# A change to a kernel

A Trainium2 kernel in raw Bass for eight cores. Each change is traced through the code before it is run; then its result is given, and at the end why.

## The inputs

From the reference program:

~~~python
D_MODEL = 1024
BATCH = 16
SEQ = 2048
DEPTH = 1
DEC_BATCH = 128
DEC_SEQ = 8
PAST_LEN = 16384
PAGE_SIZE = 128
N_HEADS = 8
QK_NOPE = 64
QK_ROPE = 32
QK_HEAD = QK_NOPE + QK_ROPE
V_HEAD = 64
Q_LORA = 384
KV_LORA = 256
ROPE_THETA = 10000.0
ATTN_SCALE = QK_HEAD ** -0.5
Q_BLOCK = 128
CONV_DIM = 512
CONV_WIDTH = 3
D_FF = int(math.ceil(8 * D_MODEL / 3 / 256)) * 256
ALPHA = (2.0 * DEPTH) ** 0.25
BETA = (8.0 * DEPTH) ** -0.25
LN_EPS = 1e-5
RMS_EPS = 1e-6
SPLITS = [Q_LORA, Q_LORA + KV_LORA, Q_LORA + KV_LORA + QK_ROPE, Q_LORA + KV_LORA + QK_ROPE + 3 * CONV_DIM]
N_IN = SPLITS[-1] + 2 * D_MODEL
def setup_inputs(seed: int = 0) -> dict:
    key = jax.random.key(seed)
    ks = jax.random.split(key, 32)
    n_pages = PAST_LEN // PAGE_SIZE
    n_pool = -(-5 * DEC_BATCH * n_pages // 4)
    L = DEPTH
    def nrm(k, shape, scale):
        return jax.random.normal(k, shape, jnp.float32) * scale
    page_table = jax.random.permutation(ks[5], n_pool)[:DEC_BATCH * n_pages].reshape(DEC_BATCH, n_pages).astype(jnp.int32)
    return {
        'x_prompt': nrm(ks[0], (BATCH, SEQ, D_MODEL), 1.0),
        'x_sample': nrm(ks[1], (DEC_BATCH, DEC_SEQ, D_MODEL), 1.0),
        'cache_kv_latent': nrm(ks[2], (L, n_pool, PAGE_SIZE, KV_LORA), 1.0),
        'cache_k_rope': nrm(ks[3], (L, n_pool, PAGE_SIZE, QK_ROPE), 1.0),
        'state_conv': nrm(ks[4], (L, DEC_BATCH, CONV_WIDTH - 1, CONV_DIM), 1.0),
        'page_table': page_table,
        'c_prompt': nrm(ks[6], (BATCH, D_MODEL), 1.0),
        'c_sample': nrm(ks[7], (DEC_BATCH, D_MODEL), 1.0),
        'w_ada': nrm(ks[8], (L, D_MODEL, 6 * D_MODEL), 0.5 * D_MODEL ** -0.5),
        'b_ada': nrm(ks[9], (L, 6 * D_MODEL), 0.01),
        'w_in': nrm(ks[10], (L, D_MODEL, N_IN), D_MODEL ** -0.5),
        'q_norm_g': 1.0 + nrm(ks[11], (L, Q_LORA), 0.01),
        'kv_norm_g': 1.0 + nrm(ks[12], (L, KV_LORA), 0.01),
        'w_uq': nrm(ks[13], (L, Q_LORA, N_HEADS * QK_HEAD), Q_LORA ** -0.5),
        'w_ukv': nrm(ks[14], (L, KV_LORA, N_HEADS, QK_NOPE + V_HEAD), KV_LORA ** -0.5),
        'w_oa': nrm(ks[15], (L, N_HEADS * V_HEAD, D_MODEL), BETA * (N_HEADS * V_HEAD) ** -0.5),
        'conv_w': nrm(ks[16], (L, CONV_WIDTH, CONV_DIM), CONV_WIDTH ** -0.5),
        'w_oc': nrm(ks[17], (L, CONV_DIM, D_MODEL), BETA * CONV_DIM ** -0.5),
        'w_o': nrm(ks[18], (L, D_MODEL, D_MODEL), BETA * D_MODEL ** -0.5),
        'ln1_g': 1.0 + nrm(ks[19], (L, D_MODEL), 0.01),
        'ln1_b': nrm(ks[20], (L, D_MODEL), 0.01),
        'w_ff1': nrm(ks[21], (L, D_MODEL, D_FF), D_MODEL ** -0.5),
        'w_ff3': nrm(ks[22], (L, D_MODEL, D_FF), D_MODEL ** -0.5),
        'w_ff2': nrm(ks[23], (L, D_FF, D_MODEL), BETA * D_FF ** -0.5),
        'ln2_g': 1.0 + nrm(ks[24], (L, D_MODEL), 0.01),
        'ln2_b': nrm(ks[25], (L, D_MODEL), 0.01),
    }
~~~

## The kernel

This version passes the check below. Parts that the changes do not touch are left out, as marked.

~~~python
import numpy as np
import ml_dtypes
from contextlib import ExitStack
import concourse.bass as bass
import concourse.mybir as mybir
from concourse.bass_utils import run_bass_kernel_spmd
F32 = mybir.dt.float32
BF16 = mybir.dt.bfloat16
I32 = mybir.dt.int32
AF = mybir.ActivationFunctionType
ALU = mybir.AluOpType
AX = mybir.AxisListType
D = 1024
NH = 8
QKN, QKR, QKH, VH = 64, 32, 96, 64
QL, KVL = 384, 256
KR0 = QL + KVL
CD = 512
DFF = 2816
NIN = 4256
DEPTH = 1
ALPHA = (2.0 * DEPTH) ** 0.25
# ... lines 23 to 25 left out
PB, SB, T = 2, 16, 8
PAGE = 128
LAT = KVL + QKR
NEG = -30000.0
# ... lines 30 to 34 left out
NV = PB + SB
TS = 4
SW = 128 * TS
NFC = DFF // 128
NFG = NFC // 2
# ... lines 40 to 43 left out
def build(SEQ, NPG, NPOOL):
    NST = SEQ // SW
    NS = PB * NST
    NTS = SEQ // 128
# ... lines 48 to 57 left out
    xp = din("xp", [PB * SEQ, D]); xs = din("xs", [128, D])
# ... lines 59 to 64 left out
    qg_d = din("q_norm_g", [1, QL]); kvg_d = din("kv_norm_g", [1, KVL]); convw_d = din("conv_w", [128, 4, 3])
    lnd = [din(n, [1, D]) for n in ("ln1_g", "ln1_b", "ln2_g", "ln2_b")]
    ropep_d = din("ropep", [128, NTS, 2, QKR]); ropes_d = din("ropes", [128, 2, QKR])
    ident_d = din("ident", [128, 128], BF16); maskc_d = din("maskc", [128, 128], BF16); maskt_d = din("maskt", [128, 128], BF16)
    mnew_d = din("mnew", [128, 240], BF16); ones_d = din("ones", [2, NH * SEQ], BF16)
    yp = dout("yp", [PB * SEQ, D]); ys = dout("ys", [128, D])
    latp = dout("latp", [PB * SEQ, KVL]); krp = dout("krp", [PB * SEQ, QKR]); convp = dout("convp", [PB, 128, 4, 2])
    lats = dout("lats", [128, KVL]); krs = dout("krs", [128, QKR]); convs = dout("convs", [128, 4, SB, 2])
    hT_d = dtmp("hT_d", [NS + 1, 128, 8, SW], BF16); oT_d = dtmp("oT_d", [NS + 1, 128, 4, SW], BF16)
    qT_d = dtmp("qT_d", [NS, QKH, NH, SW], BF16); K_d = dtmp("K_d", [PB, QKH, NH, SEQ], BF16); V_d = dtmp("V_d", [PB, 128, NH, NTS * (VH + 1)], BF16)
    cbT_d = dtmp("cbT_d", [NS + 1, 128, 4, SW], BF16); h2T_d = dtmp("h2T_d", [NS + 1, 128, 8, SW], BF16)
    x1_d = dtmp("x1_d", [PB * SEQ + 128, D], F32); ada_d = dtmp("ada_d", [3, 128, 4 * D], F32)
    base = (nc.sbuf_base + 191) // 64 * 64
    mark = {"at": base}
    def sb(name, shape, dt=F32):
        off = mark["at"]
        n = 1
        for s in shape[1:]:
            n *= s
        mark["at"] = off + (n * (2 if dt == BF16 else 4) + 31) // 32 * 32
        assert mark["at"] <= nc.sbuf_usable_end, (name, mark["at"])
        return nc.alloc_sbuf_tensor_at("sb_" + name, list(shape), dt, offset=off)
# ... lines 87 to 98 stand in the diff
    mx = [sb(f"mx{i}", [128, TS, 2]) for i in range(2)]; nmx = [sb(f"nmx{i}", [128, TS]) for i in range(2)]
    nm = [sb(f"nm{i}", [128, TS, 2], BF16) for i in range(2)]; rl = [sb(f"rl{i}", [128, TS, 1]) for i in range(2)]
# ... lines 101 to 106 stand in the diff
    XT = [sb(f"XT{a}", [128, 2, TOK, 128], BF16) for a in range(2)]; XR = sb("XR", [128, 2, 2, 128], BF16)
    Ps = sb("Ps", [128, TOK * 128], BF16); PTs = sb("PTs", [128, TOK, 128], BF16)
    accs = sb("accs", [128, KVL]); olat = sb("olat", [128, KVL], BF16)
    QaT = sb("QaT", [128, 2, SB, 64], BF16); QrZ = sb("QrZ", [128, 4, SB, 64], BF16); OLT = sb("OLT", [128, 2, NH, 128], BF16)
    nTs = sb("nTs", [128, 5, 128], BF16); nbs = sb("nbs", [128, 1, KR0], BF16); krTs = sb("krTs", [32, 128], BF16); oTs = sb("oTs", [128, 4, 128], BF16)
    w_kv = sb("w_kv", [128, 2, NH * 128], BF16)
    w1_begin = mark["at"]
    mark["at"] = c_end
    wada = sb("wada", [128, 8, 2 * D], BF16); cTf = sb("cTf", [128, 8, NV]); cTs = sb("cTs", [128, 8, NV], BF16); cTexp = sb("cTexp", [128, 3, 8, 128], BF16)
    assert mark["at"] <= c_end + NXB * TOK * LAT * 2 + 8192 + 1024 + 4096
    mark["at"] = w1_begin
    w_in1 = sb("w_in1", [128, 8, GATE0], BF16); w_uq = sb("w_uq", [128, 3, NH * QKH], BF16)
    hT = [sb(f"hT{i}", [128, 8, SW], BF16) for i in range(2)]; xr = [sb(f"xr{i}", [128, SW]) for i in range(NXR)]
    Z = sb("Z", [128, TS, CONV0])
    nb_begin = mark["at"]
    nb = sb("nb", [128, TS, KR0], BF16); nT = sb("nT", [128, 5, SW], BF16)
    krt = sb("krt", [128, TS, QKR]); krb = sb("krb", [128, TS, QKR], BF16)
    rt1 = [sb(f"rt1_{i}", [128, NH, QKR]) for i in range(2)]; rt2 = [sb(f"rt2_{i}", [128, NH, QKR]) for i in range(2)]
    qb = [sb(f"qb{i}", [128, NH, QKH], BF16) for i in range(2)]; qTp = sb("qTp", [QKH, NH, SW], BF16)
    ks_begin = mark["at"]
    Kst = sb("Kst", [QKN, NH, SW], BF16); krS = sb("krS", [QKR, 1, SW], BF16)
    vs_begin = mark["at"]
# ... lines 129 to 131 left out
    cg_begin = mark["at"]
    cg = [sb(f"cg{i}", [128, SW]) for i in range(2)]; cvt = [sb(f"cvt{i}", [128, SW]) for i in range(2)]; cbT = sb("cbT", [128, 4, SW], BF16)
    p_end = mark["at"]
    mark["at"] = ks_begin
    adst = [sb(f"adst{i}", [128, D]) for i in range(2)]
    mark["at"] = u_begin
    badat = [sb(f"badat{i}", [128, D]) for i in range(2)]
    mark["at"] = vs_begin
    Us = sb("Us", [128, 4, SB, 2 + T])
    mark["at"] = nb_begin
    wukT = sb("wukT", [64, NH, KVL], BF16)
    mark["at"] = cg_begin
    junk = [sb(f"junk{i}", [128, SW], BF16) for i in range(2)]
    mark["at"] = w1_begin
    Kt = sb("Kt", [QKH + 2, NH, SEQ], BF16); V = sb("V", [128, NH, NTS, VH + 1], BF16)
    mark["at"] = max(mark["at"], w1_begin + 49408)
    qT = [sb(f"qT{i}", [QKH + 2, NH, SW], BF16) for i in range(2)]
    PTb = [sb(f"PTb{i}", [128, 2 * SW], BF16) for i in range(3)]; O = sb("O", [128, TS, NH * VH], BF16); oT = sb("oT", [128, 4, SW], BF16)
    att_end = mark["at"]
    w_g = sb("w_g", [128, 8, 2 * D], BF16); w_oa = sb("w_oa", [128, 4, D], BF16); w_oc = sb("w_oc", [128, 4, D], BF16)
    mark["at"] = c_end
    hT2 = sb("hT2", [128, 8, SW], BF16); oT2 = sb("oT2", [128, 4, SW], BF16); cb2 = sb("cb2", [128, 4, SW], BF16)
# ... lines 154 to 188 stand in the diff
    bank_out = [sem(f"bank_out{i}") for i in range(8)]
    ps_full = sem("ps_full")
    ring_at, small_at, small = [0], [0], [6, 7]
# ... lines 192 to 198 left out
    def bank_bf(*k):
        return bank(*k).bitcast(BF16)
    def dbl(*k):
        return pair[bank_of[k] // 2][:, :]
    def dbl_bf(*k):
        return pair[bank_of[k] // 2][:, :].bitcast(BF16)
    def full(*k):
        return ps_full, filled_at[k]
    def freed(*k):
        return bank_out[bank_of[k]], freed_at[k]
    const_ld, c_ld, w1_ld, wada_ld, bada_ld = (sem(n) for n in ("const_ld", "c_ld", "w1_ld", "wada_ld", "bada_ld"))
    ada_st = [sem("ada_st0"), sem("ada_st1")]; c_silu = sem("c_silu"); c_exp = sem("c_exp"); adaf_rdy = sem("adaf_rdy")
    x_ld = [sem(f"x_ld{i}") for i in range(NXR)]
    hs_rdy, h_rdy, hT_st = sem("hs_rdy"), sem("h_rdy"), sem("hT_st")
    sq_rdy, sd_rdy, rinv_rdy, nb_rdy, ckv_rdy, lat_st = (sem(n) for n in ("sq_rdy", "sd_rdy", "rinv_rdy", "nb_rdy", "ckv_rdy", "lat_st"))
    krt_rdy, krb_rdy, kr_st = sem("krt_rdy"), sem("krb_rdy"), sem("kr_st")
    qnope_rdy, qr_rdy = sem("qnope_rdy"), sem("qr_rdy")
    cg_rdy, cb_st, cvo_st, us_ld, us_rdy, cvo_rdy = (sem(n) for n in ("cg_rdy", "cb_st", "cvo_st", "us_ld", "us_rdy", "cvo_rdy"))
    k_st, v_st, q_st, q_ld = sem("k_st"), sem("v_st"), sem("q_st"), [sem("q_ld0"), sem("q_ld1")]; k_ld = [sem(f"k_ld{i}") for i in range(NH)]; v_ld = [sem(f"v_ld{i}") for i in range(NH)]
    kv_ones, qrz_zero, qrz_act, qrz_dve, eps_rdy = sem("kv_ones"), sem("qrz_zero"), sem("qrz_act"), sem("qrz_dve"), sem("eps_rdy")
    nm_rdy, pv_done, o_rdy, oT_st = sem("nm_rdy"), sem("pv_done"), sem("o_rdy"), sem("oT_st")
# ... lines 220 to 229 stand in the diff
    NCONST = 11
    def tiles(p):
        return TS if p else 1
# ... lines 233 to 236 left out
    def tiles_a(a):
        return TS if a < NS else 1
# ... lines 239 to 277 left out
    def weave(steps, third, h0, h1, n_yield):
        y, k = 0, h0
        for _ in steps:
            y += 1
            while k < h0 + (h1 - h0) * y // n_yield:
                third(k)
                k += 1
# ... lines 285 to 290 stand in the diff
            if k[0] in SMALL:
                b = small[small_at[0] % len(small)]
                small_at[0] += 1
            else:
                b = ring_at[0] % 6
                ring_at[0] += 1
            if last_out[b]:
                h.wait_ge(*last_out[b])
            n_out[b] += 1
            n_full[0] += 1
            last_out[b] = (bank_out[b], n_out[b])
            bank_of[k], filled_at[k], freed_at[k] = b, n_full[0], n_out[b]
            return bank(*k)
# ... lines 304 to 315 left out
        def filled(m):
            m.then_inc(ps_full, 1)
# ... lines 318 to 552 left out
        def sample_values(i):
# ... lines 554 to 562 left out
            if k == NU:
# ... lines 564 to 566 left out
                for kc in range(2):
                    m = h.transpose(o[:, kc * 128:(kc + 1) * 128], olat[:, kc * 128:(kc + 1) * 128], ident[:])
                filled(m)
        def sample_out():
            h.wait_ge(*freed("ol", NPAIR - 1))
            o = open1("of")
# ... lines 573 to 576 left out
            filled(m)
        def merge(a):
            n = 128 * tiles_a(a)
            h.wait_ge(a2_ld, 48 * (a + 1))
            if a == 0:
                h.wait_ge(wg_ld, 16 * 16)
            for mc in range(8):
                cc = slice(mc * 128, (mc + 1) * 128)
                o = open2("gg", a, mc)
                for g in range(2):
                    m = mm(o[:, g * 512:g * 512 + n], lambda kc: w_g[:, kc, g * D + mc * 128:g * D + (mc + 1) * 128], lambda kc: hT2[:, kc, 0:n], 8)
                filled(m)
# ... lines 589 to 602 stand in the diff
            h.wait_ge(m_rdy, 8 * (a + 1))
            for t in range(tiles_a(a)):
                o = open2("wo", a, t)
# ... lines 606 to 611 stand in the diff
            for c in range(NFC):
                if a == 0 and c % 2 == 0:
                    h.wait_ge(fw_ld[c // 2], 32)
                o = open2("ff", a, c)
                for i, w in enumerate(("f1", "f3")):
# ... lines 617 to 622 stand in the diff
            for t in range(tiles_a(a)):
                o = open2("f2", a, t)
                for c in range(2):
                    for k in range(NFC):
                        if t == 0 and c == 0:
                            h.wait_ge(*freed("ff", a, k))
                        m = h.matmul(o[:, c * 512:(c + 1) * 512], aT[:, k, t * 128:(t + 1) * 128], w_f2[:, k, c * 512:(c + 1) * 512], start=k == 0, stop=k == NFC - 1)
                filled(m)
# ... lines 631 to 633 left out
        o = open1("af")
        for mc in range(16):
            m = mm(o[:, mc * NV:(mc + 1) * NV], lambda kc: wada[:, kc, mc * 128:(mc + 1) * 128], lambda kc: cTs[:, kc, :], 8)
        filled(m)
        h.wait_ge(w1_ld, 16 * 13)
        for kc in range(2):
            open1("wuk", kc)
            o = bank_bf("wuk", kc)
            for hh in range(NH):
                m = h.transpose(o[0:QKN, hh * 128:(hh + 1) * 128], w_kv[:, kc, hh * 128:hh * 128 + QKN], ident[:])
            filled(m)
        for _ in proj(0):
# ... lines 646 to 648 left out
        for half in range(2):
            h.wait_ge(wada_ld, 16 * 8 * (half + 2))
            for v in range(3):
                for c in range(2):
                    o = open2("at", half, v, c)
                    for s in range(2):
                        c0 = c * D + s * 512
                        m = mm(o[:, s * 512:(s + 1) * 512], lambda kc: cTexp[:, v, kc, :], lambda kc: wada[:, kc, c0:c0 + 512], 8)
                    filled(m)
        def third(k):
# ... lines 659 to 661 left out
            elif k % 3 == 0:
# ... lines 663 to 670 left out
        h.wait_ge(*last_out[7])
        small.remove(7)
        weave(attention(), third, H_PROJ, N_THIRD, Y_ATT)
# ... lines 674 to 686 stand in the diff
    def act_program(h):
        past, n_up = [], {}
        def up(ins, s):
            ins.then_inc(s, 1)
            n_up[s] = n_up.get(s, 0) + 1
            past.append((s, n_up[s]))
        def out(ins, *k):
            ins.then_inc(freed(*k)[0], 1)
            past.append(freed(*k))
        def after(n=2):
            if len(past) >= n:
                h.wait_ge(*past[-n])
# ... lines 699 to 843 left out
        up(h.activation(out=cTs[:], in_=cTf[:], func=AF.Silu), c_silu)
        for _ in proj(0):
# ... lines 846 to 848 left out
        for j in range(2):
            after()
            up(h.copy(out=QrZ[32 * j:32 * j + 32, j, :, :].rearrange("p s (h t) -> p h s t", t=T), in_=qTp[QKN:QKH, :, 0:128].rearrange("p h (s t) -> p h s t", t=T)), qrz_act)
        for kc in range(8):
            modulate(1, kc)
        def third(k):
            i = k // 3
            if i + 1 < NUNIT:
                if k % 3 == 0:
                    sample_pages(i + 1)
                elif k % 3 == 2:
                    sample_weights(i + 1)
        sample_weights(0)
        weave((y for p in range(1, NS + 1) for y in proj(p)), third, 0, H_PROJ, Y_PROJ)
        weave(attention(), third, H_PROJ, N_THIRD, Y_ATT)
        def normalise(a, t):
# ... lines 865 to 898 stand in the diff
            up(h.activation(out=RB[t][:], in_=RB[t][:], func=AF.Identity, scale=lrs2[:, t:t + 1], bias=nmr2[:, t:t + 1]), xh2_rdy)
        for a in range(NS + 2):
            nt = tiles_a(a - 1) if a else 0
            for c in range(NFC):
                if c == 1 and a:
                    h.wait_ge(mv2_rdy, a)
                    after()
                    up(h.activation(out=lsd2[:, 0:nt], in_=mv2[:, 0:nt, 1], func=AF.Sqrt, bias=epsl[:, 0:1], scale=1.0), lsd2_rdy)
                if a <= NS:
                    n = 128 * tiles_a(a)
                    h.wait_ge(*full("ff", a, c))
                    if c >= 2:
                        h.wait_ge(*freed("ff", a, c - 2))
                    elif a:
# ... lines 913 to 918 stand in the diff
        past, n_up = [], {}
        def up(ins, s=dve_step):
            ins.then_inc(s, 1)
            n_up[s] = n_up.get(s, 0) + 1
            past.append((s, n_up[s]))
        def out(ins, *k):
            ins.then_inc(freed(*k)[0], 1)
            past.append(freed(*k))
        def after(n=2):
            if len(past) >= n:
                h.wait_ge(*past[-n])
        def mul(o, a, b):
            return h.tensor_tensor(out=o, in0=a, in1=b, op=ALU.mult)
        def add(o, a, b):
            return h.tensor_tensor(out=o, in0=a, in1=b, op=ALU.add)
        def copy(o, a):
            return h.tensor_copy(out=o, in_=a)
# ... lines 936 to 1207 left out
        up(h.tensor_scalar_add(out=adaF[:, 8:16, :], in0=adaF[:, 8:16, :], scalar1=1.0), adaf_rdy)
# ... lines 1209 to 1221 left out
        for _ in proj(0):
# ... lines 1223 to 1242 left out
                        out(h.scalar_tensor_tensor(out=adst[k % 2][:], in0=src, scalar=1.0, in1=badat[c][:], op0=ALU.add, op1=ALU.add), "at", half, v, c)
                    else:
                        out(add(adst[k % 2][:], src, badat[c][:]), "at", half, v, c)
        def third(k):
# ... lines 1247 to 1249 left out
            elif k % 3 == 0:
# ... lines 1251 to 1261 left out
        out(copy(oTs[:, :, :], bank("of").rearrange("p (c q) -> p c q", q=128)), "of")
        def stats(r, b, m, s):
            for i in range(2):
                after(1 if i == 0 else 2)
                up(h.bn_stats(out=b[:, i, :], in_=r[:, i * 512:(i + 1) * 512]))
            after(1)
            up(h.bn_aggr(out=m, in_=b[:].rearrange("p a b -> p (a b)")), s)
        def scale_and_shift(nt, m, sd_, rs, nm_, s):
            after()
# ... lines 1271 to 1314 stand in the diff
                if a <= NS:
                    n = 128 * tiles_a(a)
                    h.wait_ge(silu_rdy, NFC * a + c + 1)
                    if a and c == 0:
# ... lines 1319 to 1324 stand in the diff
                if c % 2 == 1 and 5 <= c < 5 + 2 * nprev:
                    t = (c - 5) // 2
                    h.wait_ge(xh2_rdy, (a - 1) * TS + t + 1)
                    h.wait_ge(ln2_ld, 32)
                    after()
                    up(mul(RB[t][:], RB[t][:], ln2[0][:]))
                    after(1)
                    up(add(RB[t][:], RB[t][:], ln2[1][:]), y_rdy)
            if a <= NS:
                for t in range(tiles_a(a)):
# ... lines 1335 to 1345 stand in the diff
        h.wait_ge(eps_rdy, 1)
        h.memset(epsl[:], LN_EPS).then_inc(eps_rdy, 1)
        h.wait_ge(eps_rdy, 2)
        h.memset(gkbc[:, KVL:LAT], 1.0).then_inc(eps_rdy, 1)
        for kc in range(8):
            h.dma_start(out=wada[:, kc, :], in_=wd["w_ada"][kc * 128:(kc + 1) * 128, 0:2 * D]).then_inc(wada_ld, 16)
# ... lines 1352 to 1360 left out
        for half in range(2):
            h.wait_ge(*(full("at", 0, 2, 1) if half else full("af")))
            for kc in range(8):
                h.dma_start(out=wada[:, kc, :], in_=wd["w_ada"][kc * 128:(kc + 1) * 128, (half + 1) * 2 * D:(half + 2) * 2 * D]).then_inc(wada_ld, 16)
# ... lines 1365 to 1374 left out
        for n in range(NPU):
            pr, g = n // NU, n % NU
            if n >= n_first and weights:
                if n == n_first:
# ... lines 1379 to 1384 left out
                    h.wait_ge(cvo_st, 16 * (PB + 1))
                weight_load()
            for a in range(2):
# ... lines 1388 to 1390 left out
                h.indirect_dma_start(out=Xb[m % NXB][:, :], out_offset=None, in_=pool_d[g][:, :],
                                     in_offset=bass.IndirectOffsetOnAxis(ap=ptT[0:NPG, 2 * pr + a:2 * pr + a + 1], axis=0)).then_inc(xb_ld[m % NXB], 16)
# ... lines 1393 to 1398 left out
        def ff_load(g):
            for n in ("f1", "f3"):
                h.dma_start(out=w_f[n, g][:], in_=wd["w_f" + n].rearrange("(k p) n -> p k n", p=128)[:, :, g * 256:(g + 1) * 256]).then_inc(fw_ld[g], 16)
        for g in range(NEARLY):
            ff_load(g)
# ... lines 1404 to 1406 left out
            if s is pool_step:
                n_step[0] += 1
                h.wait_ge(pool_step, n_step[0])
# ... lines 1410 to 1416 stand in the diff
            for t in range(tiles_a(a)):
                n = a * TS + t
                h.wait_ge(xh_rdy, n + 1)
                if n:
                    h.wait_ge(h2_rdy, n)
                step(h.tensor_tensor(out=ptmp[:], in0=R[t][:], in1=G2[:], op=ALU.mult))
# ... lines 1423 to 1433 stand in the diff
        h.dma_start(out=cTf[:], in_=cT_d).then_inc(c_ld, 16)
        for o, i in ((ident[:], ident_d), (maskc[:], maskc_d), (maskt[:], maskt_d), (mnew[:], mnew_d), (qgbc[:], qg_d.partition_broadcast(128)),
                     (gkbc[:, 0:KVL], kvg_d.partition_broadcast(128)), (convw[:], convw_d), (ropep[:], ropep_d), (ropes[:], ropes_d), (badaf[:], badaf_d), (ptT[0:NPG, :], pt_d)):
            h.dma_start(out=o, in_=i).then_inc(const_ld, 16)
        def x_load(p):
            for kc in range(8):
# ... lines 1440 to 1442 left out
                if p:
                    src = xpT[kc * 128:(kc + 1) * 128, (p - 1) * SW:p * SW]
# ... lines 1445 to 1449 left out
        for c in range(2):
            h.dma_start(out=badat[c][:], in_=bada_d[:, (2 + c) * D:(3 + c) * D].partition_broadcast(128)).then_inc(bada_ld, 16)
        for p in range(NS + 1):
            nt, n, b = tiles(p), 128 * tiles(p), (p - 1) // NST
            r0 = (p - 1) * SW
            h.wait_ge(*hs(p, 7))
            h.dma_start(out=hT_d[spill(p), :, :, 0:n], in_=hT[p % 2][:, :, 0:n]).then_inc(hT_st, 16)
# ... lines 1457 to 1461 left out
            h.dma_start(out=latp[r0:r0 + n, :].rearrange("(t q) l -> q t l", q=128) if p else lats.rearrange("(t q) l -> q t l", q=128), in_=Z[:, 0:nt, QL:KR0]).then_inc(lat_st, 16)
            if p:
# ... lines 1464 to 1466 left out
                h.dma_start(out=K_d[b, 0:QKN, :, pos:pos + SW], in_=Kst[:]).then_inc(k_st, 16)
# ... lines 1468 to 1470 left out
                for hh in range(NH):
                    h.dma_start(out=K_d[b, QKN:QKH, hh, pos:pos + SW], in_=krS[:, 0, :]).then_inc(k_st, 16)
# ... lines 1473 to 1476 left out
            h.dma_start(out=cbT_d[spill(p), :, :, 0:n], in_=cbT[:, :, 0:n]).then_inc(cb_st, 16)
# ... lines 1478 to 1480 left out
            else:
                for half in range(2):
                    if half:
                        h.wait_ge(*freed("at", 0, 2, 1))
                        for c in range(2):
                            h.dma_start(out=badat[c][:], in_=bada_d[:, (4 + c) * D:(5 + c) * D].partition_broadcast(128)).then_inc(bada_ld, 16)
                    for v in range(3):
                        for c in range(2):
                            k = half * 6 + v * 2 + c
                            h.wait_ge(*freed("at", half, v, c))
                            h.dma_start(out=ada_d[v, :, (half * 2 + c) * D:(half * 2 + c + 1) * D], in_=adst[k % 2][:]).then_inc(ada_st[k % 2], 16)
# ... lines 1492 to 1508 left out
        for p in range(1, NS + 1):
            if p < NS:
                q_load(p + 1)
            if p > 1:
                h.wait_ge(*freed("oT", p - 1))
                h.dma_start(out=oT_d[p - 2], in_=oT[:]).then_inc(oT_st, 16)
# ... lines 1515 to 1520 left out
        h.dma_start(out=oT_d[NS - 1], in_=oT[:]).then_inc(oT_st, 16)
        h.wait_ge(*freed("of"))
        h.dma_start(out=oT_d[NS, :, :, 0:128], in_=oTs[:]).then_inc(oT_st, 16)
# ... lines 1524 to 1558 stand in the diff
        h.wait_ge(h2T_st[1], 16 * (NT // 2))
        for i in range(2):
            h.dma_start(out=ln2[i][:], in_=lnd[2 + i].partition_broadcast(128)).then_inc(ln2_ld, 16)
        for a in range(NS + 2):
            if a <= NS:
# ... lines 1564 to 1570 stand in the diff
                    h.dma_start(out=x_rows(yp, a - 1, t) if a - 1 < NS else ys, in_=RB[t][:]).then_inc(y_st[t], 16)
                if a <= NS and t < tiles_a(a):
                    if a:
                        h.wait_ge(y_st[t], 16 * a)
                    h.dma_start(out=RB[t][:], in_=x_rows(x1_d, a, t)).then_inc(xb2_ld[t], 16)
            if a <= NS and (a == 0 or group_a(a) != group_a(a - 1)):
                if a:
                    h.wait_ge(mv2_rdy, a)
                h.dma_start(out=g2bc[:], in_=ada_d[group_a(a), :, 3 * D:4 * D]).then_inc(g2_ld, 16)
# ... lines 1580 to 1582 left out
    with nc.Block() as block:
        @block.tensor
        def _(h):
            pe_program(h)
        @block.scalar
        def _(h):
            act_program(h)
        @block.vector
        def _(h):
            dve_program(h)
        @block.gpsimd
        def _(h):
            pool_program(h)
        @block.sync
        def _(h):
# ... lines 1598 to 1606 left out
def run(inputs, SEQ, NPG, NPOOL, PAST):
# ... lines 1608 to 1619 left out
    common["ropes"] = f(np.tile(rope_tables(PAST + np.arange(T)), (SB, 1, 1)))
    common["ident"] = np.eye(128, dtype=np.float32).astype(ml_dtypes.bfloat16)
    mc = np.where(np.arange(128)[None, :] <= np.arange(128)[:, None], 0.0, NEG).astype(np.float32)
    common["maskc"] = mc.astype(ml_dtypes.bfloat16); common["maskt"] = f(mc.T).astype(ml_dtypes.bfloat16)
    mnew = np.full((128, 240), NEG, np.float32)
# ... lines 1625 to 1635 left out
    xp = f(inputs["x_prompt"]); xs = f(inputs["x_sample"]); ptab = f(inputs["page_table"]).astype(np.int32)
# ... lines 1637 to 1648 left out
    R = res.results
# ... lines 1650 to 1657 left out
def kernel(**inputs):
    SEQ = inputs["x_prompt"].shape[1]
# ... lines 1660 to 1662 left out
~~~

## The check

Each version is built for the chip and then run in the instruction-level simulator with its race detector on. The run must end, and the outputs must be finite and agree with the reference within bounds. A version can fail by a data race, a semaphore race, a deadlock, NaN or inf, wrong values, a read of memory that it has not written, or a refusal by the build. The simulator fills memory that was never written with NaN and refuses most reads of bytes that still belong to an earlier tile.

## Change 1, to the kernel above

~~~diff
--- before.py
+++ after.py
@@ -87,12 +87,6 @@
     def sem(name):
         return es.enter_context(nc.semaphore(name))
     ident = sb("ident", [128, 128], BF16); epsr = sb("epsr", [128, 1]); epsl = sb("epsl", [128, 1])
-    b_begin = mark["at"]
-    maskc = sb("maskc", [128, 128], BF16); maskt = sb("maskt", [128, 128], BF16); mnew = sb("mnew", [128, 240], BF16)
-    qgbc = sb("qgbc", [128, QL]); gkbc = sb("gkbc", [128, LAT]); convw = sb("convw", [128, 4, 3])
-    ropep = sb("ropep", [128, NTS, 2, QKR]); ropes = sb("ropes", [128, 2, QKR])
-    adaF = sb("adaF", [128, 16, NV]); badaf = sb("badaf", [128, 16]); ptT = sb("ptT", [128, SB], I32)
-    smalls = mark["at"]
     bst = sb("bst", [128, 2, 6]); mv = sb("mv", [128, TS, 2]); lsd = sb("lsd", [128, TS]); lrs = sb("lrs", [128, TS]); nmr = sb("nmr", [128, TS])
     bst2 = sb("bst2", [128, 2, 6]); mv2 = sb("mv2", [128, TS, 2]); lsd2 = sb("lsd2", [128, TS]); lrs2 = sb("lrs2", [128, TS]); nmr2 = sb("nmr2", [128, TS])
     ss = sb("ss", [128, 2, 4]); sd = sb("sd", [128, 2, 4]); rinv = sb("rinv", [128, 2, 4])
@@ -101,6 +95,11 @@
     smx = sb("smx", [128, 1]); sm_n = [sb(f"sm_n{i}", [128, 1]) for i in range(2)]
     sm_c = [sb(f"sm_c{i}", [128, 1]) for i in range(2)]; sm_s = [sb(f"sm_s{i}", [128, 1]) for i in range(2)]
     sm_l = sb("sm_l", [128, 1]); sm_r = sb("sm_r", [128, 1])
+    b_begin = mark["at"]
+    maskc = sb("maskc", [128, 128], BF16); maskt = sb("maskt", [128, 128], BF16); mnew = sb("mnew", [128, 240], BF16)
+    qgbc = sb("qgbc", [128, QL]); gkbc = sb("gkbc", [128, LAT]); convw = sb("convw", [128, 4, 3])
+    ropep = sb("ropep", [128, NTS, 2, QKR]); ropes = sb("ropes", [128, 2, QKR])
+    adaF = sb("adaF", [128, 16, NV]); badaf = sb("badaf", [128, 16]); ptT = sb("ptT", [128, SB], I32)
     csi = sb("csi", [128, 4, SB, 2]); cso = sb("cso", [128, 4, SB, 2]); cpo = sb("cpo", [128, 4, 2])
     c_end = mark["at"]
     Xb = [sb(f"Xb{i}", [128, TOK * LAT], BF16) for i in range(NXB)]
@@ -154,35 +153,35 @@
     mT = sb("mT", [128, 8, SW], BF16); TG = [sb(f"TG{i}", [128, 2, SW]) for i in range(2)]; tmpA = sb("tmpA", [128, 2, SW])
     w_o = sb("w_o", [128, 8, D], BF16)
     r_begin = mark["at"]
-    R = [sb(f"R{i}", [128, D]) for i in range(TS)]; tmp = sb("tmp", [128, D]); X1 = sb("X1", [128, D]); ptmp = sb("ptmp", [128, D])
+    R = [sb(f"R{i}", [128, D]) for i in range(TS)]; tmp = sb("tmp", [128, D]); ptmp = sb("ptmp", [128, D])
     h2 = [sb(f"h2_{i}", [128, D], BF16) for i in range(2)]; h2T = [sb(f"h2T{i}", [128, 8, 128], BF16) for i in range(2)]
     g1bc = sb("g1bc", [128, D]); G2 = sb("G2", [128, D]); B2 = sb("B2", [128, D]); ln1 = sb("ln1", [128, 2, D])
-    f_begin = mark["at"]
+    a2_end = mark["at"]
     NEARLY = 4
     w_f = {}
-    for g in range(NEARLY):
+    def ff_group(g):
         for n in ("f1", "f3"):
             w_f[n, g] = sb(f"w_{n}_{g}", [128, 8, 256], BF16)
-    f_end = mark["at"]
-    assert f_end <= att_end
-    mark["at"] = att_end
-    for g in range(NEARLY, NEARLY + 6):
-        for n in ("f1", "f3"):
-            w_f[n, g] = sb(f"w_{n}_{g}", [128, 8, 256], BF16)
-    mark["at"] = c_end
-    w_f2 = sb("w_f2", [128, NFC, D], BF16)
-    for n in ("f1", "f3"):
-        w_f[n, NFG - 1] = sb(f"w_{n}_{NFG - 1}", [128, 8, 256], BF16)
-    assert mark["at"] <= r_begin
-    mark["at"] = r_begin
-    h2Tb = sb("h2Tb", [128, 8, SW], BF16); aT = sb("aT", [128, NFC, SW], BF16)
-    RB = [sb(f"RB{i}", [128, D]) for i in range(TS)]; tmpB = sb("tmpB", [128, D]); SIL = [sb(f"SIL{i}", [128, SW]) for i in range(2)]
-    assert mark["at"] <= f_begin
     mark["at"] = b_begin
     g2bc = sb("g2bc", [128, D]); ln2 = [sb("ln2g", [128, D])]
-    assert mark["at"] <= smalls
-    mark["at"] = max(f_end, att_end + 49152)
-    ln2 += [sb("ln2b", [128, D])]
+    assert mark["at"] <= c_end
+    h2Tb = sb("h2Tb", [128, 8, SW], BF16); SIL = [sb(f"SIL{i}", [128, SW]) for i in range(2)]; ln1b = [sb("ln1g", [128, D])]
+    assert mark["at"] <= c_end + 16384
+    for g in range(NEARLY + 3, NFG):
+        ff_group(g)
+    RB = [sb("RB0", [128, D])]
+    assert mark["at"] <= r_begin
+    w_f2 = sb("w_f2", [128, NFC, D], BF16)
+    RB += [sb(f"RB{i}", [128, D]) for i in range(1, TS)]
+    assert mark["at"] >= a2_end
+    for g in range(NEARLY):
+        ff_group(g)
+    assert mark["at"] <= att_end
+    late = mark["at"]
+    aT = sb("aT", [128, NFC, SW], BF16)
+    for g in range(NEARLY, NEARLY + 3):
+        ff_group(g)
+    ln2 += [sb("ln2b", [128, D])]; ln1b += [sb("ln1b", [128, D])]; tmpB = sb("tmpB", [128, D])
     pair = [es.enter_context(nc.psum_tensor(f"ps_pair{i}", [128, 1024], F32)) for i in range(3)]
     one = [es.enter_context(nc.psum_tensor(f"ps_one{i}", [128, 512], F32)) for i in range(2)]
     acc = one[1]
@@ -220,10 +219,10 @@
     xb_ld = [sem(f"xb_ld{i}") for i in range(NXB)]
     s_negm, s_corr, s_ol = sem("s_negm"), sem("s_corr"), sem("s_ol")
     wg_ld, v_ones, wo_ld, ln1_ld, ada_ld, gb_rdy = (sem(n) for n in ("wg_ld", "v_ones", "wo_ld", "ln1_ld", "ada_ld", "gb_rdy"))
-    a2_ld, m_rdy, mv_rdy, lsd_rdy, nmr_rdy, xh_rdy, x1_rdy, x1_st = (sem(n) for n in ("a2_ld", "m_rdy", "mv_rdy", "lsd_rdy", "nmr_rdy", "xh_rdy", "x1_rdy", "x1_st"))
+    a2_ld, m_rdy, mv_rdy, lsd_rdy, nmr_rdy, xh_rdy, x1_st = (sem(n) for n in ("a2_ld", "m_rdy", "mv_rdy", "lsd_rdy", "nmr_rdy", "xh_rdy", "x1_st"))
     h2_rdy, h2T_st, pool_step = sem("h2_rdy"), [sem("h2T_st0"), sem("h2T_st1")], sem("pool_step")
     fw_ld = [sem(f"fw_ld{g}") for g in range(NFG)]; f2_ld = sem("f2_ld")
-    hb_ld, g2_ld, ln2_ld = sem("hb_ld"), sem("g2_ld"), sem("ln2_ld")
+    hb_ld, g2_ld, ln2_ld, ln1b_ld, g1_ld = sem("hb_ld"), sem("g2_ld"), sem("ln2_ld"), sem("ln1b_ld"), sem("g1_ld")
     silu_rdy, mv2_rdy, lsd2_rdy, nmr2_rdy, xh2_rdy, y_rdy = (sem(n) for n in ("silu_rdy", "mv2_rdy", "lsd2_rdy", "nmr2_rdy", "xh2_rdy", "y_rdy"))
     y_st = [sem(f"y_st{t}") for t in range(TS)]; xr_ld = [sem(f"xr_ld{t}") for t in range(TS)]; xb2_ld = [sem(f"xb2_ld{t}") for t in range(TS)]
     dve_step, act_step = sem("dve_step"), sem("act_step")
@@ -285,6 +284,8 @@
         assert y == n_yield and k == h1, (y, n_yield)
     def group_a(a):
         return a // NST if a < NS else PB
+    H2_LATE = {1 + 2 * t: (NS - 1, t) for t in range(TS)}
+    H2_LATE[9] = (NS, 0)
     SMALL = ("krT", "qb", "mr", "xr", "pt", "pv", "ol", "h2T")
     def pe_program(h):
         def open1(*k):
@@ -589,14 +590,15 @@
                 o = open2("yy", a, mc)
                 mm(o[:, 0:n], lambda kc: w_oa[:, kc, cc], lambda kc: oT2[:, kc, 0:n], 4)
                 filled(mm(o[:, 512:512 + n], lambda kc: w_oc[:, kc, cc], lambda kc: cb2[:, kc, 0:n], 4))
-        def h2_transposes(a):
-            for t in range(tiles_a(a)):
-                h.wait_ge(h2_rdy, a * TS + t + 1)
-                open1("h2T", a, t)
-                o = bank_bf("h2T", a, t)
-                for j in range(8):
-                    m = h.transpose(o[:, j * 128:(j + 1) * 128], h2[t % 2][:, j * 128:(j + 1) * 128], ident[:])
-                filled(m)
+                if 0 < a < NS and mc >= 5:
+                    h2_transposes(a - 1, mc - 5)
+        def h2_transposes(a, t):
+            h.wait_ge(h2_rdy, a * TS + t + 1)
+            open1("h2T", a, t)
+            o = bank_bf("h2T", a, t)
+            for j in range(8):
+                m = h.transpose(o[:, j * 128:(j + 1) * 128], h2[t % 2][:, j * 128:(j + 1) * 128], ident[:])
+            filled(m)
         def out_proj(a):
             if a == 0:
                 h.wait_ge(wo_ld, 16 * 8)
@@ -606,6 +608,8 @@
                 for c in range(2):
                     m = mm(o[:, c * 512:(c + 1) * 512], lambda kc: mT[:, kc, t * 128:(t + 1) * 128], lambda kc: w_o[:, kc, c * 512:(c + 1) * 512], 8)
                 filled(m)
+                if 0 < a < NS and t == 1:
+                    h2_transposes(a - 1, 3)
         def ffn_up(a):
             n = 128 * tiles_a(a)
             h.wait_ge(hb_ld, 16 * (a + 1))
@@ -617,6 +621,8 @@
                     wt = w_f[w, c // 2]
                     m = mm(o[:, i * 512:i * 512 + n], lambda kc: wt[:, kc, (c % 2) * 128:(c % 2) * 128 + 128], lambda kc: h2Tb[:, kc, 0:n], 8)
                 filled(m)
+                if a == 0 and c in H2_LATE:
+                    h2_transposes(*H2_LATE[c])
         def ffn_down(a):
             if a == 0:
                 h.wait_ge(f2_ld, 16 * 11)
@@ -674,13 +680,9 @@
         small.append(7)
         last_out[7] = None
         sample_out()
-        for a in range(NS + 2):
-            if a <= NS:
-                merge(a)
-            if a:
-                h2_transposes(a - 1)
-            if a <= NS:
-                out_proj(a)
+        for a in range(NS + 1):
+            merge(a)
+            out_proj(a)
         for a in range(NS + 1):
             ffn_up(a)
             ffn_down(a)
@@ -865,34 +867,36 @@
             h.wait_ge(nmr_rdy, a + 1)
             after()
             up(h.activation(out=R[t][:], in_=R[t][:], func=AF.Identity, scale=lrs[:, t:t + 1], bias=nmr[:, t:t + 1]), xh_rdy)
-        def h2_out(a):
-            for t in range(tiles_a(a)):
-                n = a * TS + t
-                h.wait_ge(*full("h2T", a, t))
-                if n >= 2:
-                    h.wait_ge(h2T_st[n % 2], 16 * (n // 2))
-                after()
-                out(h.copy(out=h2T[n % 2][:].rearrange("p k q -> p (k q)"), in_=bank_bf("h2T", a, t)), "h2T", a, t)
-        for a in range(NS + 2):
+        def h2_out(a, t):
+            n = a * TS + t
+            h.wait_ge(*full("h2T", a, t))
+            if n >= 2:
+                h.wait_ge(h2T_st[n % 2], 16 * (n // 2))
+            after()
+            out(h.copy(out=h2T[n % 2][:].rearrange("p k q -> p (k q)"), in_=bank_bf("h2T", a, t)), "h2T", a, t)
+        def deviation(a):
+            h.wait_ge(mv_rdy, a + 1)
+            after()
+            nt = tiles_a(a)
+            up(h.activation(out=lsd[:, 0:nt], in_=mv[:, 0:nt, 1], func=AF.Sqrt, bias=epsl[:, 0:1], scale=1.0), lsd_rdy)
+        for a in range(NS + 1):
             for mc in range(8):
                 if mc == 0 and a:
-                    h.wait_ge(mv_rdy, a)
-                    after()
-                    nt = tiles_a(a - 1)
-                    up(h.activation(out=lsd[:, 0:nt], in_=mv[:, 0:nt, 1], func=AF.Sqrt, bias=epsl[:, 0:1], scale=1.0), lsd_rdy)
-                if a <= NS:
-                    n = 128 * tiles_a(a)
-                    h.wait_ge(*full("gg", a, mc))
-                    if mc >= 2:
-                        h.wait_ge(*freed("yy", a, mc - 2))
-                    elif a:
-                        h.wait_ge(*freed("yy", a - 1, 6 + mc))
-                    after()
-                    out(h.activation(out=TG[mc % 2][:, :, 0:n], in_=dbl("gg", a, mc).rearrange("p (g k) -> p g k", k=512)[:, :, 0:n], func=AF.Tanh, scale=0.5), "gg", a, mc)
-                if a and 1 <= mc <= tiles_a(a - 1):
+                    deviation(a - 1)
+                n = 128 * tiles_a(a)
+                h.wait_ge(*full("gg", a, mc))
+                if mc >= 2:
+                    h.wait_ge(*freed("yy", a, mc - 2))
+                elif a:
+                    h.wait_ge(*freed("yy", a - 1, 6 + mc))
+                after()
+                out(h.activation(out=TG[mc % 2][:, :, 0:n], in_=dbl("gg", a, mc).rearrange("p (g k) -> p g k", k=512)[:, :, 0:n], func=AF.Tanh, scale=0.5), "gg", a, mc)
+                if a and 1 <= mc <= TS:
                     normalise(a - 1, mc - 1)
-            if a:
-                h2_out(a - 1)
+                if 0 < a < NS and mc >= 5:
+                    h2_out(a - 1, mc - 5)
+            if 0 < a < NS:
+                h2_out(a - 1, 3)
         def normalise2(a, t):
             h.wait_ge(nmr2_rdy, a + 1)
             after()
@@ -913,6 +917,13 @@
                         h.wait_ge(*freed("ff", a - 1, NFC - 2 + c))
                     after()
                     up(h.activation(out=SIL[c % 2][:, 0:n], in_=dbl("ff", a, c)[:, 0:n], func=AF.Silu), silu_rdy)
+                    if a == 0:
+                        if c == 1:
+                            deviation(NS)
+                        if c == 3:
+                            normalise(NS, 0)
+                        if c in H2_LATE:
+                            h2_out(*H2_LATE[c])
                 if c % 2 == 1 and 3 <= c < 3 + 2 * nt:
                     normalise2(a - 1, (c - 3) // 2)
     def dve_program(h):
@@ -1271,44 +1282,32 @@
             up(h.reciprocal(out=rs[:, 0:nt], in_=sd_[:, 0:nt]))
             after(1)
             up(h.scalar_tensor_tensor(out=nm_[:, 0:nt], in0=m[:, 0:nt, 0], scalar=-1.0, in1=rs[:, 0:nt], op0=ALU.mult, op1=ALU.mult), s)
-        for a in range(NS + 2):
+        for a in range(NS + 1):
             nprev = tiles_a(a - 1) if a else 0
+            n = 128 * tiles_a(a)
             for mc in range(8):
-                if a <= NS:
-                    n = 128 * tiles_a(a)
-                    h.wait_ge(*freed("gg", a, mc))
-                    h.wait_ge(*full("yy", a, mc))
-                    after(1)
-                    out(h.scalar_tensor_tensor(out=tmpA[:, :, 0:n], in0=TG[mc % 2][:, :, 0:n], scalar=1.0, in1=dbl("yy", a, mc).rearrange("p (g k) -> p g k", k=512)[:, :, 0:n],
-                                               op0=ALU.add, op1=ALU.mult), "yy", a, mc)
-                    if a and mc == 0:
-                        h.wait_ge(*full("wo", a - 1, nprev - 1))
-                    after(1)
-                    up(add(mT[:, mc, 0:n], tmpA[:, 0, 0:n], tmpA[:, 1, 0:n]), m_rdy)
+                h.wait_ge(*freed("gg", a, mc))
+                h.wait_ge(*full("yy", a, mc))
+                after(1)
+                out(h.scalar_tensor_tensor(out=tmpA[:, :, 0:n], in0=TG[mc % 2][:, :, 0:n], scalar=1.0, in1=dbl("yy", a, mc).rearrange("p (g k) -> p g k", k=512)[:, :, 0:n],
+                                           op0=ALU.add, op1=ALU.mult), "yy", a, mc)
+                if a and mc == 0:
+                    h.wait_ge(*full("wo", a - 1, nprev - 1))
+                after(1)
+                up(add(mT[:, mc, 0:n], tmpA[:, 0, 0:n], tmpA[:, 1, 0:n]), m_rdy)
                 if a and mc == 0:
                     h.wait_ge(lsd_rdy, a)
                     scale_and_shift(nprev, mv, lsd, lrs, nmr, nmr_rdy)
-                if 3 <= mc < 3 + nprev:
-                    t = mc - 3
-                    m = (a - 1) * TS + t
-                    h.wait_ge(xh_rdy, m + 1)
-                    h.wait_ge(ln1_ld, 32)
-                    h.wait_ge(x1_st, 16 * m)
-                    after()
-                    up(mul(X1[:], R[t][:], ln1[:, 0, :]))
-                    after(1)
-                    up(add(X1[:], X1[:], ln1[:, 1, :]), x1_rdy)
-            if a <= NS:
-                for t in range(tiles_a(a)):
-                    h.wait_ge(*full("wo", a, t))
-                    if t == 0:
-                        h.wait_ge(ada_ld, 48 * (group_a(a) + 1))
-                    h.wait_ge(xr_ld[t], 16 * (a + 1))
-                    after(1)
-                    out(h.scalar_tensor_tensor(out=tmp[:], in0=dbl("wo", a, t), scalar=0.5, in1=g1bc[:], op0=ALU.mult, op1=ALU.mult), "wo", a, t)
-                    after(1)
-                    up(h.scalar_tensor_tensor(out=R[t][:], in0=R[t][:], scalar=ALPHA, in1=tmp[:], op0=ALU.mult, op1=ALU.add))
-                    stats(R[t], bst, mv[:, t, :], mv_rdy if t == tiles_a(a) - 1 else dve_step)
+            for t in range(tiles_a(a)):
+                h.wait_ge(*full("wo", a, t))
+                if t == 0:
+                    h.wait_ge(g1_ld, 16 * (group_a(a) + 1))
+                h.wait_ge(xr_ld[t], 16 * (a + 1))
+                after(1)
+                out(h.scalar_tensor_tensor(out=tmp[:], in0=dbl("wo", a, t), scalar=0.5, in1=g1bc[:], op0=ALU.mult, op1=ALU.mult), "wo", a, t)
+                after(1)
+                up(h.scalar_tensor_tensor(out=R[t][:], in0=R[t][:], scalar=ALPHA, in1=tmp[:], op0=ALU.mult, op1=ALU.add))
+                stats(R[t], bst, mv[:, t, :], mv_rdy if t == tiles_a(a) - 1 else dve_step)
         for a in range(NS + 2):
             nprev = tiles_a(a - 1) if a else 0
             for c in range(NFC):
@@ -1319,6 +1318,20 @@
                         h.wait_ge(*full("f2", a - 1, nprev - 1))
                     after()
                     out(mul(aT[:, c, 0:n], SIL[c % 2][:, 0:n], dbl("ff", a, c)[:, 512:512 + n]), "ff", a, c)
+                    if a == 0 and c == 1:
+                        h.wait_ge(lsd_rdy, NS + 1)
+                        scale_and_shift(1, mv, lsd, lrs, nmr, nmr_rdy)
+                    if a == 0 and c in (4, 6):
+                        h.wait_ge(ln1b_ld, 32)
+                        after(1)
+                        up(h.tensor_scalar(out=ln1b[c // 2 - 2][:], in0=ln1b[c // 2 - 2][:], scalar1=ALPHA, scalar2=None, op0=ALU.mult))
+                    if c >= 12 and c % 2 == 0 and (c - 12) // 2 < tiles_a(a):
+                        t = (c - 12) // 2
+                        h.wait_ge(xb2_ld[t], 16 * (a + 1))
+                        after(1)
+                        up(mul(RB[t][:], RB[t][:], ln1b[0][:]))
+                        after(1)
+                        up(add(RB[t][:], RB[t][:], ln1b[1][:]))
                 if a and c == 1:
                     h.wait_ge(lsd2_rdy, a)
                     scale_and_shift(nprev, mv2, lsd2, lrs2, nmr2, nmr2_rdy)
@@ -1335,11 +1348,10 @@
                     h.wait_ge(*full("f2", a, t))
                     if t == 0:
                         h.wait_ge(g2_ld, 16 * (group_a(a) + 1))
-                    h.wait_ge(xb2_ld[t], 16 * (a + 1))
                     after(1)
                     out(mul(tmpB[:], dbl("f2", a, t), g2bc[:]), "f2", a, t)
                     after(1)
-                    up(h.scalar_tensor_tensor(out=RB[t][:], in0=RB[t][:], scalar=ALPHA, in1=tmpB[:], op0=ALU.mult, op1=ALU.add))
+                    up(add(RB[t][:], RB[t][:], tmpB[:]))
                     stats(RB[t], bst2, mv2[:, t, :], mv2_rdy if t == tiles_a(a) - 1 else dve_step)
     def pool_program(h):
         h.memset(epsr[:], RMS_EPS).then_inc(eps_rdy, 1)
@@ -1410,7 +1422,7 @@
         h.wait_ge(ln1_ld, 32)
         for a in range(NS + 1):
             if a == 0 or group_a(a) != group_a(a - 1):
-                h.wait_ge(ada_ld, 48 * (group_a(a) + 1))
+                h.wait_ge(ada_ld, 32 * (group_a(a) + 1))
                 step(h.tensor_tensor(out=ptmp[:], in0=G2[:], in1=ln1[:, 1, :], op=ALU.mult))
                 step(h.tensor_tensor(out=B2[:], in0=B2[:], in1=ptmp[:], op=ALU.add))
                 step(h.tensor_tensor(out=G2[:], in0=G2[:], in1=ln1[:, 0, :], op=ALU.mult))
@@ -1423,11 +1435,19 @@
                 if n >= 2:
                     h.wait_ge(*full("h2T", (n - 2) // TS, (n - 2) % TS))
                 step(h.tensor_tensor(out=h2[n % 2][:], in0=ptmp[:], in1=B2[:], op=ALU.add), h2_rdy)
-        h.wait_ge(*full("yy", NS, 7))
-        for g in range(NEARLY, NFG - 1):
-            ff_load(g)
-        h.wait_ge(*full("wo", NS, 0))
-        ff_load(NFG - 1)
+                if (a, t) == (NS - 1, 0):
+                    h.wait_ge(*full("yy", NS, 7))
+                    for g in range(NEARLY, NEARLY + 3):
+                        ff_load(g)
+                if (a, t) == (NS - 1, 1):
+                    h.wait_ge(*full("wo", NS, 0))
+                    for g in range(NEARLY + 3, NFG):
+                        ff_load(g)
+        NT = NS * TS + 1
+        h.wait_ge(*full("h2T", NS, 0))
+        h.wait_ge(x1_st, 16 * NT)
+        h.wait_ge(h2T_st[0], 16 * ((NT + 1) // 2))
+        h.wait_ge(h2T_st[1], 16 * (NT // 2))
         for k in range(11):
             h.dma_start(out=w_f2[:, 2 * k:2 * k + 2, :], in_=wd["w_ff2"].rearrange("(k p) n -> p k n", p=128)[:, 2 * k:2 * k + 2, :]).then_inc(f2_ld, 16)
     def sp_program(h):
@@ -1524,35 +1544,61 @@
         h.wait_ge(oT_st, 16 * (NS + 1))
         def x_rows(t_, a, t):
             return t_[a * SW + t * 128:a * SW + (t + 1) * 128, :]
-        def ada_load(g):
-            for o, c in ((g1bc, 0), (B2, 1), (G2, 2)):
+        def gate_row_load(g):
+            h.dma_start(out=g1bc[:], in_=ada_d[g, :, 0:D]).then_inc(g1_ld, 16)
+        def rows_load(g):
+            for o, c in ((B2, 1), (G2, 2)):
                 h.dma_start(out=o[:], in_=ada_d[g, :, c * D:(c + 1) * D]).then_inc(ada_ld, 16)
+        def h2T_store(a, t):
+            h.wait_ge(*freed("h2T", a, t))
+            h.dma_start(out=h2T_d[a, :, :, t * 128:(t + 1) * 128], in_=h2T[t % 2][:]).then_inc(h2T_st[t % 2], 16)
+        def x1_store(a, t):
+            h.wait_ge(xh_rdy, a * TS + t + 1)
+            h.dma_start(out=x_rows(x1_d, a, t), in_=R[t][:]).then_inc(x1_st, 16)
+        def row_load(a, t):
+            if a:
+                h.wait_ge(h2_rdy, (a - 1) * TS + t + 1)
+                h.wait_ge(x1_st, 16 * TS * a)
+            if t < tiles_a(a):
+                h.dma_start(out=R[t][:], in_=x_rows(xp, a, t) if a < NS else xs).then_inc(xr_ld[t], 16)
         for i in range(2):
             h.dma_start(out=ln1[:, i, :], in_=lnd[i].partition_broadcast(128)).then_inc(ln1_ld, 16)
-        for a in range(NS + 2):
-            if a <= NS:
-                n = 128 * tiles_a(a)
-                if a:
-                    h.wait_ge(*full("yy", a - 1, 7))
-                for o, i in ((hT2, hT_d), (oT2, oT_d), (cb2, cbT_d)):
-                    h.dma_start(out=o[:, :, 0:n], in_=i[a, :, :, 0:n]).then_inc(a2_ld, 16)
-            for t in range(TS):
-                if a and t < tiles_a(a - 1):
-                    m = (a - 1) * TS + t
-                    h.wait_ge(x1_rdy, m + 1)
-                    h.dma_start(out=x_rows(x1_d, a - 1, t), in_=X1[:]).then_inc(x1_st, 16)
-                    h.wait_ge(h2_rdy, m + 1)
-                if a <= NS and t < tiles_a(a):
-                    h.dma_start(out=R[t][:], in_=x_rows(xp, a, t) if a < NS else xs).then_inc(xr_ld[t], 16)
-            if a <= NS and (a == 0 or group_a(a) != group_a(a - 1)):
+        for a in range(NS + 1):
+            n = 128 * tiles_a(a)
+            new_group = a == 0 or group_a(a) != group_a(a - 1)
+            if a:
+                h.wait_ge(*full("yy", a - 1, 7))
+            for o, i in ((hT2, hT_d), (oT2, oT_d), (cb2, cbT_d)):
+                h.dma_start(out=o[:, :, 0:n], in_=i[a, :, :, 0:n]).then_inc(a2_ld, 16)
+            if a >= 2:
+                h2T_store(a - 2, 3)
+            if new_group:
                 if a:
                     h.wait_ge(mv_rdy, a)
-                ada_load(group_a(a))
+                gate_row_load(group_a(a))
+            if a == 0:
+                rows_load(0)
             if a:
-                for t in range(tiles_a(a - 1)):
-                    m = (a - 1) * TS + t
-                    h.wait_ge(*freed("h2T", a - 1, t))
-                    h.dma_start(out=h2T_d[a - 1, :, :, t * 128:(t + 1) * 128], in_=h2T[m % 2][:]).then_inc(h2T_st[m % 2], 16)
+                for t in range(TS):
+                    x1_store(a - 1, t)
+            if a < NS:
+                for t in range(TS):
+                    row_load(a, t)
+                    if a and 1 <= t:
+                        h2T_store(a - 1, t - 1)
+                if new_group and a:
+                    rows_load(group_a(a))
+        row_load(NS, 0)
+        h.wait_ge(*full("yy", NS, 7))
+        h.dma_start(out=h2Tb[:], in_=h2T_d[0]).then_inc(hb_ld, 16)
+        for t in range(TS):
+            h2T_store(NS - 1, t)
+        h.wait_ge(h2_rdy, NS * TS)
+        rows_load(PB)
+        for o, i in ((ln1b[0], 0), (ln1b[1], 1)):
+            h.dma_start(out=o[:], in_=lnd[i].partition_broadcast(128)).then_inc(ln1b_ld, 16)
+        x1_store(NS, 0)
+        h2T_store(NS, 0)
         NT = NS * TS + 1
         h.wait_ge(x1_st, 16 * NT)
         h.wait_ge(h2T_st[0], 16 * ((NT + 1) // 2))
@@ -1564,7 +1610,7 @@
                 n = 128 * tiles_a(a)
                 if a:
                     h.wait_ge(*full("ff", a - 1, NFC - 1))
-                h.dma_start(out=h2Tb[:, :, 0:n], in_=h2T_d[a, :, :, 0:n]).then_inc(hb_ld, 16)
+                    h.dma_start(out=h2Tb[:, :, 0:n], in_=h2T_d[a, :, :, 0:n]).then_inc(hb_ld, 16)
             for t in range(TS):
                 if a and t < tiles_a(a - 1):
                     h.wait_ge(y_rdy, (a - 1) * TS + t + 1)
~~~

### Trace

1. The diff, hunk by hunk.
   - Constants: the mask/norm block moves next to `csi`; `c_end` keeps its sum.
   - Layout: `X1` goes. `h2Tb`, `SIL`, `ln1b[0]`, groups 7-10, `RB`, `w_f2`, groups 0-3, `aT`, groups 4-6, `ln2[1]`, `ln1b[1]` and `tmpB` form one chain from `b_begin`.
   - Semaphores: `x1_rdy` goes; `ln1b_ld` and `g1_ld` arrive.
   - `H2_LATE` maps FFN steps 1, 3, 5, 7, 9 to late transposes.
   - PE: `h2_transposes(a, t)` is spread over merge, `out_proj` and `ffn_up(0)`.
   - ACT: `h2_out(a, t)` and `deviation` are spread the same way.
   - DVE: the `X1` affine goes; `ln1b` is scaled at c = 4 and 6; `RB` gets the affine at c = 12, 14 and so on.
   - Pool: gate counts become 32 per group; FFN weight loads move.
   - SP: `x1_store`, `row_load`, `h2T_store` and `rows_load` are reordered; `h2Tb` for a = 0 is loaded early.

2. Space. With SEQ 2048, NTS is 16, so `b_begin` to `c_end` is 256+256+480+1536+1152+64+4096+256+1152+64+64+512+512+32 = 10432 bytes. The new chain up to `late` is 8192+16384+32768+4096+45056+12288+32768 = 151552, so `late` is `c_end`+141120.
   - The old `f_end <= att_end` put `att_end` at or above `c_end`+143360, so `assert mark["at"] <= att_end` holds.
   - `a2_end` is `c_end`+106496; groups 0-3 start at `c_end`+108352, so `>=` holds. `RB0` ends at `c_end`+51008, below `r_begin` at +53248.
   - The top adds 22528+24576+12288 and is `c_end`+200512. The constants before `b_begin` come to 1344 bytes, so the top is `base`+212288. The Trainium skill's SBUF page gives about 208 KiB usable, 212992 bytes, which leaves 704 for `base`. `nc.sbuf_base` is not printed, so this is likely to fit but not proved.

3. Are reused bytes still live? Groups 4-6 lie over `w_g`/`w_oa`/`w_oc` and load after `full("yy", NS, 7)`, PE's last read of those. Groups 7-10 lie over `cb2`, `mT`, `TG`, `tmpA` and `w_o`; `full("wo", NS, 0)` is the last reader, since a = NS has one tile. `w_f2` covers `R`, `h2`, `h2T`, `G2`; Pool first waits `full("h2T", NS, 0)`, `x1_st` and both `h2T_st`. These overlays are ordered.

4. Rows. `row_load(a, t)` overwrites `R[t]` after `h2_rdy >= (a-1)*TS+t+1` (Pool's read) and `x1_st >= 16*TS*a` (all earlier stores). The DVE reader of `R` is gone with `x1_rdy`, and no wait on that name remains. `ada_ld` now grows by 32 per group and Pool waits 32, 64, 96. `g1_ld` grows by 16 per group, and DVE waits for that. The counts agree.

5. Merge phase, NS = 8, middle trip a = 3. PE emits `h2T(2,0)` after yy(3,5), `h2T(2,1)` after yy(3,6), `h2T(2,2)` after yy(3,7), `h2T(2,3)` after wo(3,1).
   - ACT normalises tiles 0-3 at mc = 1-4, ahead of the transposes. Pool tile 2 waits `h2T(2,0)`, already issued. ACT `h2_out(2,2)`, n = 10, needs `h2T_st[0] >= 80`, which is the store of n = 8; SP issues that after `row_load(3,1)`, which needs only h2 of n = 9.
   - Is there a cycle here? No: each wait points to an earlier item. First trip a = 0 has no transposes.

6. The tail, a = 8, on SP. The order is `x1_store(7, 0..3)`, `row_load(8,0)`, the wait on yy(8,7), the `h2Tb` load, `h2T_store(7,0)` to `h2T_store(7,3)`, `h2_rdy >= 32`, `rows_load(2)`, and only then the two `ln1b` loads with `.then_inc(ln1b_ld, 16)`. No other printed line raises `ln1b_ld`.
   - `h2T_store(7,3)` begins with `h.wait_ge(*freed("h2T", a, t))`. So `ln1b_ld` stays 0 until ACT has run `h2_out(7,3)`.

7. When does ACT run that? `H2_LATE = {1 + 2 * t: (NS - 1, t) ...}` gives 1→(7,0), 3→(7,1), 5→(7,2), 7→(7,3). The call `h2_out(*H2_LATE[c])` sits after the Silu of that step, so tile 3 comes after the Silu of c = 7. That Silu first executes `h.wait_ge(*freed("ff", a, c - 2))`, here `freed("ff", 0, 5)`.

8. Who frees ff(0,5)? DVE does, with `out(mul(aT[:, c, 0:n], ...), "ff", a, c)` at c = 5. DVE by hand for a = 0:
   - c = 0: multiply. c = 1: multiply, then `lsd_rdy >= 9`, supplied by ACT's `deviation(NS)` at c = 1. c = 2 and 3: multiply.
   - c = 4: the multiply frees ff(0,4). Then `if a == 0 and c in (4, 6):` runs `h.wait_ge(ln1b_ld, 32)`.
   - c = 5 lies behind that wait on the same queue.

   The skill's PSUM page states that the VectorE and ScalarE queues are strict FIFO, so c = 5 cannot pass it.

9. Does the wait at c = 4 ever clear? ACT can run c = 5 (needs ff(0,3)) with `h2_out(7,2)`, and c = 6 (needs ff(0,4), freed). At c = 7 it needs ff(0,5).
   - DVE c = 4 waits for `ln1b_ld`; that waits for SP past `h2T_store(7,3)`; that waits for ACT's c = 7; that waits for DVE c = 5.
   - The cycle has four edges and no way out.

10. Could another increment satisfy an edge? `freed("ff", 0, 5)` is a count on its bank's `bank_out`, reached only when that filling is evacuated. The body of `open2` is left out, but the evacuating instruction is the DVE multiply. `freed("h2T", 7, 3)` comes only from `h2_out(7,3)`. Timing does not matter: ACT reaches `h2_out(7,3)` only beyond ff(0,5), on every schedule.

11. Remaining places, briefly. PE's late `h2T(8,0)` at c = 9 needs `rows_load(2)`, which precedes the `ln1b` loads and also sits behind `h2T_store(7,3)`. The `RB` affine at c = 12 to 18 multiplies by `ln1b` already scaled by `ALPHA`, matching the dropped scalar in `add(RB[t][:], RB[t][:], tmpB[:])`. `h2T_d[0]` is complete before the early `h2Tb` read, because ACT's later `h2T_st` waits covered those stores. No race showed up ahead of the stall.

12. Weighing. The build may have a few hundred bytes to spare in SBUF, a minor doubt. The certain fault is the cycle at the first FFN block: DVE stopped after c = 4 on `ln1b_ld`, ACT at c = 7 on ff(0,5), SP on `h2T_store(7,3)`. The run should stop there before any final `yp` row is written, so the forecast is a deadlock.

Verdict before the run: it deadlocks (chance of passing: 3 in 100).

### Result

The version deadlocked.

~~~text
DeadlockException: Deadlock detected!
simulate(): machine quiescent with 5 timeline(s) still parked — deadlock:
  Core 0: SP waits for ACT, ACT waits for DVE, DVE waits for SP.
  Core 0: SP is stuck at I-46891 (EventSemaphore, just before kernel.py:1554): bank_out7 (Sem107) is 126 and must be >= 127. ACT I-35394 (TensorCopy, kernel.py:876) would add 1, but comes 6 instructions after I-35388, where ACT is stuck.
  Core 0: ACT is stuck at I-35388 (EventSemaphore, just before kernel.py:919): bank_out0 (Sem100) is 480 and must be >= 481. DVE I-43681 (TensorTensor, kernel.py:942) would add 1, but comes 5 instructions after I-43676, where DVE is stuck; 75 more instructions would add to it.
  Core 0: DVE is stuck at I-43676 (EventSemaphore, just before kernel.py:1327): ln1b_ld (Sem213) is 0 and must be >= 32. SP I-46896 (DMACopy, kernel.py:1599) would add 16, but comes 5 instructions after I-46891, where SP is stuck; 1 more instruction would add to it.
  Core 0: PL is stuck at I-46125 (EventSemaphore, just before kernel.py:1426): ada_ld (Sem185) is 64 and must be >= 96. SP I-46894 (DMACopy, kernel.py:1551) would add 16, but comes 3 instructions after I-46891, where SP is stuck; 1 more instruction would add to it.
  Core 0: PE is stuck at I-25718 (EventSemaphore, just before kernel.py:321): bank_out0 (Sem100) is 480 and must be >= 481. DVE I-43681 (TensorTensor, kernel.py:942) would add 1, but comes 5 instructions after I-43676, where DVE is stuck; 75 more instructions would add to it.
~~~

## Trying a fix

Steps 6 to 9 found this cycle. DVE's `ln1b_ld` at 0 of 32 is the c = 4 wait, ACT's `bank_out0` at 480 of 481 is ff(0,5), and SP's `bank_out7` at 126 of 127 is `h2T_store(7, 3)`; Pool and PE only queue behind them.

~~~diff
--- before.py
+++ after.py
@@ -1592,10 +1592,10 @@
         h.wait_ge(*full("yy", NS, 7))
         h.dma_start(out=h2Tb[:], in_=h2T_d[0]).then_inc(hb_ld, 16)
+        for o, i in ((ln1b[0], 0), (ln1b[1], 1)):
+            h.dma_start(out=o[:], in_=lnd[i].partition_broadcast(128)).then_inc(ln1b_ld, 16)
         for t in range(TS):
             h2T_store(NS - 1, t)
         h.wait_ge(h2_rdy, NS * TS)
         rows_load(PB)
-        for o, i in ((ln1b[0], 0), (ln1b[1], 1)):
-            h.dma_start(out=o[:], in_=lnd[i].partition_broadcast(128)).then_inc(ln1b_ld, 16)
         x1_store(NS, 0)
         h2T_store(NS, 0)
~~~

Both `ln1b` loads now follow `full("yy", NS, 7)` and precede every late store, so DVE's c = 4 wait needs no FFN progress. That wait also covers the old readers of `oT2`, `cb2` and `w_oc`, over which the two rows lie. Counts and space stay unchanged. `rows_load(PB)` still precedes PE's c = 9 transpose. The remaining risk is a race or second stall that the first one hid in the overlays or the c = 12 affine. Chance of passing: 84 in 100.

The patched version passed the check.

The run confirms that the stall is gone and that no second one lay behind it; the patched version was not run on a chip. The patch cures the fault and gives up no part of the change: the same two loads only go out earlier. The forecast's "`w_oc`" guesses at left-out lines, since `att_end` is not printed as a number; `full("yy", NS, 7)` follows PE's reads of `w_g`, `w_oa` and `w_oc` alike.

## Why change 1 failed

The rule: a wait holds the instructions behind it on its engine's queue, so what it waits for must not depend on them. The code shows the order on SP; step 8 cites the strict FIFO of ScalarE and VectorE. Before the change, DVE's affine used `ln1`, loaded ahead of the merge loop and all its stores. A chip would hang as well; the hangs page lists unsatisfiable semaphore waits as a cause (not run).

The trace in hindsight. The forecast of a deadlock was right, and steps 6 to 9 decided it.

Step 4 is too wide in "The DVE reader of `R` is gone": only the `X1` affine went, and `in0=R[t][:]` and `stats(R[t], ...)` still read `R` on DVE, before ACT raises `xh_rdy` for that tile.

Step 5 is false in "which needs only h2 of n=9": `row_load(3,1)` also waits `x1_st >= 16*TS*a`, 192, twelve stores. No cycle follows, since ACT normalises at mc = 1 to 4 and reaches `h2_out` at mc = 5.

Step 7 is false in "first executes": `h.wait_ge(*full("ff", a, c))` comes before the `freed` wait.

Step 2 left `nc.sbuf_base` open; the version was built, so the space sufficed. Step 10 rested on the left-out body of `open2`; the message settles it by naming DVE's multiply. The patched version passed, which agrees with step 11: nothing behind the stall failed.

To carry over. When a load moves behind stores on one queue, follow each store's wait to the engine that releases it, and check that this engine's work does not need the load's own consumer to advance. Do this with the actual loop steps, here c = 4, 5 and 7.
